# A change to a kernel

A Trainium2 kernel in raw Bass. Each change is traced through the code before it is run; then its result is given, and at the end why.

## The inputs

From the reference program:

~~~python
D_MODEL = 1024
BATCH = 1
SEQ = 256
DEPTH = 2
HEAD_DIM = 64
N_HEADS = D_MODEL // HEAD_DIM
A_HEADS = N_HEADS // 2
B_HEADS = N_HEADS - A_HEADS
B_KV_HEADS = max(1, B_HEADS // 4)
C_HEADS = N_HEADS
C_KV_HEADS = max(1, C_HEADS // 4)
MIX_WIDTH = N_HEADS * HEAD_DIM
A_PATTERNS = ((128, 1), (512, 4), (2048, 16))
A_BLOCK = 64
B_WINDOW = 128
B_BLOCK = 128
C_BLOCK = 128
GRID_W = 64
ROPE_THETA = 10000.0
ROPE_AXIS_DIM = HEAD_DIM // 2
ALIBI_MAX_BIAS = 8.0
RMS_EPS = 1e-6
MOE_GROUPS = 4
MOE_EXPERTS = 8
MOE_TOP_K = 2
MOE_D_FF = D_MODEL // 4
A_W = A_HEADS * HEAD_DIM
B_QW = B_HEADS * HEAD_DIM
B_KVW = B_KV_HEADS * HEAD_DIM
AB_SPLITS = (A_W, 2 * A_W, 3 * A_W, 3 * A_W + B_QW, 3 * A_W + B_QW + B_KVW)
AB_PROJ = 3 * A_W + B_QW + 2 * B_KVW
C_QW = C_HEADS * HEAD_DIM
C_KVW = C_KV_HEADS * HEAD_DIM
C_SPLITS = (C_QW, C_QW + C_KVW)
C_PROJ = C_QW + 2 * C_KVW
N_EVEN = (DEPTH + 1) // 2
N_ODD = DEPTH // 2
kernel_name = 'hybrid_dilated_window_axial_hmoe'
def setup_inputs(seed: int = 0) -> dict:
    key = jax.random.key(seed)
    ks = jax.random.split(key, 21)
    def nrm(k, shape, scale):
        return jax.random.normal(k, shape, jnp.float32) * scale
    def gain(k, shape):
        return 1.0 + 0.02 * jax.random.normal(k, shape, jnp.float32)
    return {
        'x': nrm(ks[0], (BATCH, SEQ, D_MODEL), 1.0),
        'mix_norm': gain(ks[1], (DEPTH, D_MODEL)),
        'ffn_norm': gain(ks[2], (DEPTH, D_MODEL)),
        'ab_w_in': nrm(ks[3], (N_EVEN, D_MODEL, AB_PROJ), D_MODEL ** -0.5),
        'a_q_norm': gain(ks[4], (N_EVEN, HEAD_DIM)),
        'a_k_norm': gain(ks[5], (N_EVEN, HEAD_DIM)),
        'b_q_norm': gain(ks[6], (N_EVEN, HEAD_DIM)),
        'b_k_norm': gain(ks[7], (N_EVEN, HEAD_DIM)),
        'b_sink': nrm(ks[8], (N_EVEN, B_HEADS), 0.5),
        'ab_w_out': nrm(ks[9], (N_EVEN, MIX_WIDTH, D_MODEL), MIX_WIDTH ** -0.5),
        'c_w_in': nrm(ks[10], (N_ODD, D_MODEL, C_PROJ), D_MODEL ** -0.5),
        'c_q_norm': gain(ks[11], (N_ODD, HEAD_DIM)),
        'c_k_norm': gain(ks[12], (N_ODD, HEAD_DIM)),
        'c_w_out': nrm(ks[13], (N_ODD, C_QW, D_MODEL), C_QW ** -0.5),
        'moe_group_w': nrm(ks[14], (DEPTH, D_MODEL, MOE_GROUPS), D_MODEL ** -0.5),
        'moe_group_b': nrm(ks[15], (DEPTH, MOE_GROUPS), 0.01),
        'moe_expert_w': nrm(ks[16], (DEPTH, MOE_GROUPS, D_MODEL, MOE_EXPERTS), D_MODEL ** -0.5),
        'moe_expert_b': nrm(ks[17], (DEPTH, MOE_GROUPS, MOE_EXPERTS), 0.01),
        'moe_w_gate': nrm(ks[18], (DEPTH, MOE_GROUPS, MOE_EXPERTS, D_MODEL, MOE_D_FF), D_MODEL ** -0.5),
        'moe_w_up': nrm(ks[19], (DEPTH, MOE_GROUPS, MOE_EXPERTS, D_MODEL, MOE_D_FF), D_MODEL ** -0.5),
        'moe_w_down': nrm(ks[20], (DEPTH, MOE_GROUPS, MOE_EXPERTS, MOE_D_FF, D_MODEL), MOE_D_FF ** -0.5),
    }
def setup_inputs(seed=0):
    import zlib
    import numpy as np
    out = dict(_drawn_inputs(seed))
    spreads = {}
    factors = {'a_q_norm': 4.461,
     'a_k_norm': 4.843,
     'b_q_norm': 4.103,
     'b_k_norm': 5.337,
     'c_q_norm': 6.049,
     'c_k_norm': 5.5,
     'moe_group_b': 4.681}
    for name, (base, spread) in spreads.items():
        noise = np.random.default_rng([zlib.crc32(name.encode()), seed]).standard_normal(out[name].shape)
        drawn = base * np.exp(spread * noise) if base else spread * noise
        out[name] = jnp.asarray(drawn.astype(out[name].dtype))
    for name, factor in factors.items():
        out[name] = (out[name] * factor).astype(out[name].dtype)
    return out
~~~

## The kernel

This version passes the check below. Parts that the changes do not touch are left out, as marked.

~~~python
from contextlib import ExitStack
import numpy as np
import concourse.bass as bass
from concourse import mybir
ALU = mybir.AluOpType
ACT = mybir.ActivationFunctionType
F32 = mybir.dt.float32
I32 = mybir.dt.int32
U32 = mybir.dt.uint32
AX = mybir.AxisListType.X
P = 128
D = 1024
SEQ = 256
NT = SEQ // P
NC = D // P
HD = 64
HEADS = 16
PAIRS = HEADS // 2
A_HEADS = B_HEADS = 8
GRID_W = 64
EPS = 1e-6
GROUPS, PER_GROUP = 4, 8
EXPERTS = GROUPS * PER_GROUP
DFF = 256
NR = GROUPS + EXPERTS
SLOTS = 32
ROUNDS = SEQ // SLOTS
BATCH = 4
BATCHES = EXPERTS // BATCH
HALF = 512
FAR = 1e30
UNIT = 2048
LOW, HIGH = 19, 4
STREAM = LOW + HIGH
SCRATCH = 1024
STAGE = BATCH
PER_BATCH = 3 * STAGE
PER_ROUND = 3 * EXPERTS
LOOP = 4
WIDE = 64
EXTRA_RING = 16
BEFORE_EXTRA = 4
SLABS = (9, 6)
OUTS = 4
S_GAIN = 0
S_IDENT = S_GAIN + 4 * NC
S_ONES = S_IDENT + P
S_HEADG = S_ONES + P
S_SINK = S_HEADG + 4
S_FIRST = S_SINK + B_HEADS
S_TRI = S_FIRST
S_IOTA = S_TRI + P
S_REV4 = S_IOTA + P
S_BASE = S_REV4 + GROUPS
S_GQ = S_BASE + EXPERTS
S_GK = S_GQ + HD
S_RW = S_GK + HD
S_RB = S_RW + 2 * NC * NR
S_FOUR = S_RB + 2 * NR
S_ALL = S_FOUR + SLOTS
def shape_constants():
    t = np.zeros((P, S_ALL), np.float32)
    t[:, S_IDENT:S_IDENT + P] = np.eye(P)
    t[:, S_TRI:S_TRI + P] = np.triu(np.ones((P, P)), 1)
    t[:, S_ONES:S_ONES + P] = 1.0
    t[:, S_FOUR:S_ALL] = np.tile(np.eye(SLOTS), (P // SLOTS, 1))
    t[:, S_IOTA:S_IOTA + P] = np.arange(1, P + 1)[None]
    t[:, S_REV4:S_REV4 + GROUPS] = np.float32(1.0e37) * np.arange(GROUPS, 0, -1)[None]
    t[:, S_BASE:S_BASE + EXPERTS] = SLOTS * np.arange(EXPERTS)[None] + 1
    return t
# ... lines 71 to 83 left out
def slope(i):
    return np.float32(2.0 ** (-8.0 * (i + 1) / HEADS))
def position_tables():
    q = (np.arange(NT)[None, :, None] * P + np.arange(P)[:, None, None])
    k = np.arange(SEQ)[None, None, :]
    dist = np.abs(q - k)
    count = (dist <= 64).astype(int)
    for window, dil in ((512, 4), (2048, 16)):
        count = count + ((dist % dil == 0) & (dist <= window // 2))
    walls = (np.where(count > 0, -np.log(np.maximum(count, 1)), FAR), np.where(dist <= 128, 0.0, FAR))
    t = [(slope(2 * (h % A_HEADS) + h // A_HEADS) * dist.astype(np.float32) + walls[h // A_HEADS].astype(np.float32))
         for h in range(HEADS)]
    return np.stack(t).astype(np.float32).reshape(HEADS, P, NT * SEQ)
SLAB_PLAN = [
    [("heads", 0, 0, 0), ("keys", 2, 0, 1), ("values", 4, 0, None),
     ("heads", 1, 2, 0), ("keys", 3, 2, 1), ("values", 5, 256, None),
     ("heads", 6, 4, 2), ("shared2", 8, 4, 3), ("heads", 7, 6, 2)],
    [("shared4", 4, 0, "k"), ("values", 5, 0, None),
     ("heads", 0, 0, "q"), ("heads", 1, 2, "q"), ("heads", 2, 4, "q"), ("heads", 3, 6, "q")],
]
def first_unit(layer, part):
    at = 0 if layer == 0 else SLABS[0] + OUTS + PER_ROUND
    return at + {"in": 0, "out": SLABS[layer], "experts": SLABS[layer] + OUTS}[part]
UNITS = first_unit(1, "experts") + PER_ROUND
PARTED = [first_unit(l, "experts") + j for l in range(2) for j in range(STAGE)]
FIRST_PART = UNIT // 4
def place_units():
    free = {s: (-1, None) for s in range(LOW)}
    loads = [-1] + [0] * STREAM
    where = []
    for layer in range(2):
        outs, experts = first_unit(layer, "out"), first_unit(layer, "experts")
        high = {s: (outs - 0.5, "heads") for s in range(LOW, LOW + HIGH)}
        high[STREAM] = (experts - 0.4, "stream")
        for n in range(first_unit(layer, "in"), experts + PER_ROUND):
            may = dict(free)
            if experts <= n < experts + PER_ROUND - LOW:
                may.update(high)
            s = min(may, key=lambda k: (may[k][0], k))
            loads[s] += 2 if may[s][1] in PARTED else 1
            where.append((s, loads[s], may[s][1]))
            seen = experts - 0.5 if outs <= n < experts else n
            (high if s >= LOW else free)[s] = (seen, n)
    return where
WHERE = place_units()
def hybrid_moe_kernel(nc, xT_d, small_d, bias_d, rope_d, ab_in, ab_out, c_in, c_out, gate_d, up_d, down_d, out_d):
    with ExitStack() as ctx:
        def sb(name, shape, dt=F32):
            return ctx.enter_context(nc.sbuf_tensor(name, shape, dt))
        def sem(name):
            return ctx.enter_context(nc.semaphore(name))
        low = [sb(f"ring{i}", [P, UNIT]) for i in range(LOW)]
        shared = sb("shared", [P, HIGH * UNIT])
        xT = sb("xT", [P, NC, SEQ])
        hT = sb("hT", [P, NC, SEQ])
        heads = sb("heads", [P, NC, SEQ])
        desk = sb("desk", [P, 2048])
        small = sb("small", [P, S_ALL])
# ... lines 142 to 165 left out
        banks = ctx.enter_context(nc.psum_tensor("banks", [P, 8, HALF], F32))
        def ring_of(n):
            s = WHERE[n][0]
            if s == STREAM:
                return xT[:, :, :].rearrange("p c t -> p (c t)")
            return low[s][:, :] if s < LOW else shared[:, (s - LOW) * UNIT:(s - LOW + 1) * UNIT]
# ... lines 172 to 183 left out
        VW = 640
# ... lines 185 to 210 left out
        last_scatter = [desk[:, at:at + SEQ] for at in (0, 256, 768, 1280)]
        r_e = desk[:, 1024:1536].rearrange("p (i t e) -> p i t e", i=8, t=NT)
        logit = desk[:, 1536:1536 + NT * NR].rearrange("p (t n) -> p t n", t=NT)
        tokens = hT[:, :, :].rearrange("p c t -> p (c t)").rearrange("p (t n) -> p t n", t=NT)
        gathered = heads[:, 0:4, :].rearrange("p c t -> p (c t)").rearrange("p (c s) -> p c s", c=NC)
        outputs = heads[:, 4:8, :].rearrange("p c t -> p (c t)")
        weighted4 = outputs.rearrange("p (t j n) -> p t j n", t=NT, j=BATCH)
        def bank(i):
            return banks[:, i, :]
        def bank2(i, a):
            return banks[:, i, :].rearrange("p (a b) -> p a b", a=a)
        UP_BANK = [0, 4]
        Y = [6, 7, 5, 1]
        s_gain = sem("gains_loaded")
        s_x = [sem(f"x_loaded{i}") for i in range(4)]
        s_w0 = [sem(f"first_slab_loaded{i}") for i in range(4)]
        s_small = sem("small_inputs_loaded")
        s_unit = [sem(f"unit_loaded{i}") for i in range(STREAM + 1)]
        s_rope = sem("rotations_loaded")
        s_used = sem("units_used")
        s_part = sem("first_parts_used")
        s_warm = sem("warm_up_ready")
        s_prep = sem("pool_prepared")
        s_pchain = sem("pool_chain")
        s_bias = [sem(f"bias_loaded{i}") for i in range(2)]
        s_dve = sem("dve_chain")
        s_h = sem("input_normalised")
        s_sqx = sem("squares_ready")
        s_presum = sem("squares_added")
        s_ms_ps = sem("square_sums_in_psum")
        s_rstd = sem("inverse_rms_ready")
        s_sqh = sem("head_squares")
        s_flat = sem("slab_normalised")
        s_slab = sem("slab_taken")
        s_val = sem("values_taken")
        s_hT_ps = sem("headT_in_psum")
        s_hT = sem("headT_ready")
# ... lines 248 to 284 left out
        class Signals:
            def __init__(self, name):
                self.unit = s_unit if name == "main" else [sem(f"extra_unit{i}") for i in range(EXTRA_RING)]
                self.used = s_used if name == "main" else sem("extra_units_used")
                self.slots = sem(name + "_slots_ready")
# ... lines 290 to 308 left out
        class Main:
            sig, slot = main, slot_main
            def __init__(self, layer):
                self.layer = layer
                self.unit0 = first_unit(layer, "experts")
                self.round = layer
            def index(self, step, place):
                return BATCHES * self.layer + place
            def weights(self, place, stage, j):
                return ring_of(self.unit0 + PER_BATCH * place + STAGE * stage + j)
            def arrived(self, eng, step, place, stage):
                for j in range(STAGE):
                    s, turn, _ = WHERE[self.unit0 + PER_BATCH * place + STAGE * stage + j]
                    eng.wait_ge(s_unit[s], 16 * turn)
            def used(self, step, place, stage):
                return self.unit0 + PER_BATCH * place + STAGE * (stage + 1)
        class Extra:
            sig, slot = extra, slot_extra
            def __init__(self, layer, rnd):
                self.layer = layer
                self.before = (ROUNDS - 1) * layer - 1 + rnd
                self.round = self.before
                self.turns = self.before * (PER_ROUND // EXTRA_RING) + 1
            def index(self, step, place):
                return self.before * BATCHES + 1 + (LOOP * step + place)
            def weights(self, place, stage, j):
                return low[(PER_BATCH * place + STAGE * stage + j) % EXTRA_RING][:, :]
            def arrived(self, eng, step, place, stage):
                for j in range(STAGE):
                    k = PER_BATCH * place + STAGE * stage + j
                    eng.wait_ge(extra.unit[k % EXTRA_RING],
                                16 * (k // EXTRA_RING + 1) + 16 * (LOOP * PER_BATCH // EXTRA_RING) * step + 16 * self.turns)
            def used(self, step, place, stage):
                return (PER_BATCH * place + STAGE * (stage + 1)) + LOOP * PER_BATCH * step + EXTRA_RING * self.turns
        PER_SLOTS = 5
        def after(eng, s, count):
            if not isinstance(count, int) or count > 0:
                eng.wait_ge(s, count)
        def start_signals(eng, per_batch):
            for s, count in per_batch:
                eng.sem_inc(s, count)
        def extra_rounds(eng, layer, one_round, counts):
            eng.wait_ge(s_most, layer + 1)
            most = eng.value_load(most_i[0:1, 0:1], min_val=0, max_val=SEQ)
            with eng.If(most > SLOTS):
# ... lines 354 to 359 left out
                eng.wait_ge(extra.combined, (ROUNDS - 1) * BATCHES * (layer + 1) + 1)
                eng.wait_ge(extra.used, (ROUNDS - 1) * PER_ROUND * (layer + 1) + EXTRA_RING)
                eng.wait_ge(extra.chain, 8 * ((ROUNDS - 1) * BATCHES * (layer + 1) + 1))
            with eng.Else():
                for s, count in counts:
                    eng.sem_inc(s, (ROUNDS - 1) * count)
        def per_round(per_batch):
            return [(s, BATCHES * count) for s, count in per_batch]
        def all_batches(eng, layer, batch, one_round, counts):
            rd = Main(layer)
            for b in range(BATCHES):
                if b == BEFORE_EXTRA:
                    extra_rounds(eng, layer, one_round, counts)
                batch(rd, 0, b)
        def loop_batches(eng, rd, batch):
            with eng.Fori(0, BATCHES // LOOP) as step:
                for place in range(LOOP):
                    batch(rd, step, place)
        def pair_place(layer, i):
            if layer == 1:
                return i // 2, (HD * (i // 2),) * 2
            if i < A_HEADS // 2:
                return i, (2 * HD * i, 2 * HD * i + HD)
            g = (2 * i - A_HEADS) // 4
            return 4 + g, (512 + HD * g,) * 2
        QK_SLAB = [[1, 4, 7, 8], [2, 3, 4, 5]]
        V_SLAB = [[2, 5, 7, 7], [1, 1, 1, 1]]
        SLAB_BANK = [[6, 7, 2, 6, 7, 6, 7, 6, 7], [2, 3, 6, 7, 6, 7]]
        NORM = [[(0, 1), (3, 4), (6, 7), (8,)], [(0,), (2,), (3,), (4,), (5,)]]
        def parts(slab, *which):
            return [("slab", slab, part) for part in which]
        def rows(*pieces):
            return [("project", cp, k) for cp, k in pieces]
        def each(what, *indices):
            return [(what, i, 0) for i in indices]
# ... lines 395 to 433 left out
        LAST_ROWS = (
            each("residual", 3) + rows((3, 0), (3, 1), (3, 2)) + each("turn_prob", 7) + rows((3, 3), (3, 4), (3, 5))
            + each("prob_values", 7) + rows((3, 6)))
        ORDER = [ORDER_0 + LAST_ROWS, ORDER_1 + LAST_ROWS]
        TURNS = [[], []]
# ... lines 439 to 444 left out
        def turns_before(layer, slab):
            return (len(TURNS[0]) if layer else 0) + sum(t[0] < slab for t in TURNS[layer])
        def norm_slabs_before(layer, slab):
            n = sum(k != "values" for k, *_ in SLAB_PLAN[0]) if layer else 0
            return n + sum(k != "values" for k, *_ in SLAB_PLAN[layer][:slab])
        NORMED = [(lay, s) for lay in range(2) for s in range(SLABS[lay]) if SLAB_PLAN[lay][s][0] != "values"]
        def values_before(layer, slab):
            n = sum(k in ("values", "shared2") for k, *_ in SLAB_PLAN[0]) if layer else 0
            return n + sum(k in ("values", "shared2") for k, *_ in SLAB_PLAN[layer][:slab])
        def slab_taken(eng, layer, s):
            if SLAB_PLAN[layer][s][0] == "values":
                eng.wait_ge(s_val, values_before(layer, s) + 1)
            else:
                eng.wait_ge(s_sqh, norm_slabs_before(layer, s) + 1)
        def head_rows(layer, s, k, part):
            which = part if SLAB_PLAN[layer][s][0] == "shared4" else k
            return normed[:, which, :].rearrange("p (t n) -> p t n", t=NT)
        def unnormed(layer, s):
            if layer == 0 and SLAB_PLAN[0][s][0] == "shared2":
                return halves
            buffers = normed if layer == 0 else unturned
            return buffers[:, norm_slabs_before(layer, s) % 2, :].rearrange("p (t n) -> p t n", t=NT)
        TOKEN_BANK = [[2, 3], [0, 4]]
        block = ctx.enter_context(nc.Block())
        @block.sync
        def _(sp):
            w0 = ab_in[0].rearrange("p (c n) -> p c n", c=NC)
            r0 = ring_of(0).rearrange("p (c n) -> p c n", c=NC)
            sp.dma_start(small[:, S_GAIN:S_FIRST], small_d[:, S_GAIN:S_FIRST]).then_inc(s_gain, 16)
            for i in range(4):
                sp.dma_start(r0[:, 2 * i:2 * i + 2, :], w0[:, 2 * i:2 * i + 2, :]).then_inc(s_w0[i], 16)
            def load(n, src):
                s, turn, was = WHERE[n]
                if was == "heads":
                    sp.wait_ge(s_att, PAIRS * (1 if n < first_unit(1, "in") else 2))
                elif was == "stream":
                    sp.wait_ge(s_logit_ps, 1 if n < first_unit(1, "in") else 2)
                elif was is not None:
                    sp.wait_ge(s_used, was + 1)
                sp.dma_start(ring_of(n), src).then_inc(s_unit[s], 16)
            def load_part(n, src, part):
                s, _, was = WHERE[n]
                cols = slice(0, FIRST_PART) if part == 0 else slice(FIRST_PART, UNIT)
                if part == 0:
                    sp.wait_ge(s_part, 1 if n < first_unit(1, "in") else 2)
                else:
                    sp.wait_ge(s_used, was + 1)
                sp.dma_start(ring_of(n)[:, cols], src[:, cols]).then_inc(s_unit[s], 16)
            for layer in range(2):
                if layer:
                    sp.wait_ge(s_used, 1 + max(n for n in range(first_unit(1, "in")) if LOW <= WHERE[n][0] < STREAM))
                    sp.dma_start(rope_all, rope_d[:, :]).then_inc(s_rope, 16)
                for s in range(layer == 0, SLABS[layer]):
                    load(first_unit(layer, "in") + s, (ab_in, c_in)[layer][s])
                    if layer == 0 and s == 2:
                        sp.dma_start(small[:, S_FIRST:S_ALL], small_d[:, S_FIRST:S_ALL]).then_inc(s_small, 16)
                        for u in extra.unit:
                            sp.sem_inc(u, 16)
                for s in range(OUTS):
                    load(first_unit(layer, "out") + s, (ab_out, c_out)[layer][s])
                weights = (gate_d, up_d, down_d)
                def expert_unit(k):
                    return weights[k % PER_BATCH // STAGE][layer, BATCH * (k // PER_BATCH) + k % STAGE]
                def load_round(rd):
                    sp.wait_ge(extra.used, EXTRA_RING * rd.turns)
                    for k in range(PER_ROUND):
                        if k >= EXTRA_RING:
                            sp.wait_ge(extra.used, EXTRA_RING * rd.turns + k - EXTRA_RING + 1)
                        e = BATCH * (k // PER_BATCH) + k % STAGE
                        sp.dma_start(low[k % EXTRA_RING][:, :], weights[k % PER_BATCH // STAGE][layer, e])\
                            .then_inc(extra.unit[k % EXTRA_RING], 16)
                for k in range(PER_ROUND):
                    if k == PER_BATCH * BEFORE_EXTRA:
                        extra_rounds(sp, layer, load_round, [(u, 16 * PER_ROUND // EXTRA_RING) for u in extra.unit])
                    n = first_unit(layer, "experts") + k
                    if WHERE[n][2] in PARTED:
                        if WHERE[n][2] == first_unit(layer, "experts"):
                            for part in range(2):
                                for j in range(STAGE):
# ... lines 524 to 526 left out
            for i in range(4):
                sp.wait_ge((s_fin_a, s_fin_v)[i % 2], i // 2 + 1)
                sp.dma_start(out_d[:, 2 * i:2 * i + 2, :], xT[:, 2 * i:2 * i + 2, :]).then_inc(s_done, 16)
            sp.wait_ge(s_done, 64)
        @block.gpsimd
        def _(pool):
            n = [0]
            def link(ins):
                n[0] += 1
                ins.then_inc(s_pchain, 1)
                pool.wait_ge(s_pchain, n[0])
            pool.wait_ge(s_gain, 16)
            G = nc.gpsimd
# ... lines 540 to 560 left out
        PREP_SINK, PREP_ROUTER, PREP_ROPE = 1, 3, 3 + 2 * NT * 3
        @block.tensor
        def _(pe):
            def slab_weights(layer, s):
                return ring_of(first_unit(layer, "in") + s).rearrange("p (c n) -> p c n", c=NC)
            def slab_arrived(layer, s):
                where, turn, _ = WHERE[first_unit(layer, "in") + s]
                pe.wait_ge(s_unit[where], 16 * turn)
            def open_slab(layer):
                if layer:
# ... lines 571 to 581 left out
            def sums(layer):
                pe.wait_ge(s_presum, layer + 1)
                if layer == 0:
                    pe.wait_ge(s_gain, 16)
                for t in range(NT):
                    ins = pe.matmul(bank(4)[:, t:t + 1], first_sq[:, t * P:(t + 1) * P], ones[:, 0:1],
                                    start=True, stop=True)
                ins.then_inc(s_ms_ps, 1)
            def slab(layer, s, part):
# ... lines 591 to 602 left out
                if part == 3:
                    ins.then_inc(s_used, 1)
            def turn(layer, s, half):
                done = turns_before(layer, s)
                k = norm_slabs_before(layer, s) % 2
# ... lines 608 to 655 left out
            def prob_values(layer, i):
                pe.wait_ge(s_pT, HEADS * layer + 2 * i + 2)
                pe.wait_ge(s_val, values_before(layer, V_SLAB[layer][i // 2] + 1))
                after(pe, s_att, PAIRS * layer + i)
                _, cols = pair_place(layer, i)
                for c in range(NT):
                    for r in range(2):
                        ins = pe.matmul(bank(4)[r * HD:(r + 1) * HD, 0:SEQ], values[:, c, cols[r]:cols[r] + HD],
                                        probT[:, r, c, :], start=(c == 0), stop=(c == NT - 1))
                ins.then_inc(s_pv_ps, 1)
            def residual(layer, cp):
                if cp != 2:
                    return
                pe.wait_ge(s_hT, turns_before(layer, SLABS[layer]))
                if layer == 0:
                    pe.wait_ge(s_x[cp], 16)
                pe.matmul(bank(Y[cp]), ident, xT[:, 2 * cp:2 * cp + 2, :].rearrange("p c t -> p (c t)"),
                          start=True, stop=False, skip_group_check=True)
            def project(layer, cp, k):
                n = first_unit(layer, "out") + k // 2
                if k == 0 and cp != 2:
                    pe.wait_ge(s_res, 3 * layer + (1, 2, 0, 3)[cp])
                pe.wait_ge(s_att, PAIRS * layer + k + 1)
                pe.wait_ge(s_unit[WHERE[n][0]], 16 * WHERE[n][1])
                w = ring_of(n).rearrange("p (c n) -> p c n", c=2)
                for c in (2 * cp, 2 * cp + 1):
                    ins = pe.matmul(bank2(Y[cp], 2)[:, c % 2, :], w[:, k % 2, c * P:(c + 1) * P], attT[:, k, :],
                                    start=False, stop=(k == PAIRS - 1 and c % 2 == 1), skip_group_check=True)
                if k == PAIRS - 1:
                    ins.then_inc(*((s_used, OUTS) if cp == 3 else (s_proj, 1)))
            def warm_up(b, src, count):
                for _ in range(count):
                    pe.matmul(bank(b)[:, 0:P], src, src, start=True, stop=True)
            def turn_tokens(layer, cp):
                pe.wait_ge((s_xv, s_xa)[cp % 2], 2 * layer + cp // 2 + 1)
                for t in range(NT):
                    for c in (2 * cp, 2 * cp + 1):
                        ins = pe.transpose(bank(TOKEN_BANK[c // 4][t])[:, c % 4 * P:(c % 4 + 1) * P],
                                           xT[:, c, t * P:(t + 1) * P], ident)
                    if cp % 2:
                        ins.then_inc(s_tt_ps, 1)
            def router(layer):
# ... lines 698 to 706 left out
                for c in range(NC):
                    wide = small[:, S_RW + (layer * NC + c) * NR:S_RW + (layer * NC + c) * NR + WIDE]
                    for t in range(NT):
                        ins = pe.matmul(bank(2)[:, t * WIDE:(t + 1) * WIDE], xT[:, c, t * P:(t + 1) * P], wide,
                                        start=(c == 0 and t == 0), stop=(c == NC - 1), skip_group_check=True)
                ins.then_inc(s_logit_ps, 1)
                pe.wait_ge(s_raw, NT * (layer + 1))
# ... lines 714 to 725 left out
                    ins = pe.matmul(bank(4)[:, 0:EXPERTS], ones, picked[:, t, :], start=(t == 0), stop=(t == NT - 1))
                ins.then_inc(s_count_ps, 1)
                warm_up(0, ident, 5)
            def turn_scatter(layer, g):
                pe.wait_ge(main.weighted, g + 1)
                for j in range(BATCH):
                    for t in range(NT):
                        ins = pe.transpose(bank2(2 + j // 2, 4)[:, 2 * (j % 2) + t, :], weighted4[:, t, j, :], ident)
                    if j % 2:
                        ins.then_inc(s_sct_ps, 1)
            def last_outputs(rd, g):
                pe.wait_ge(main.silu, g + 1)
                for k in range(2):
                    ins = pe.transpose(bank(4)[:, (2 + k) * P:(3 + k) * P], silu[:, k * P:(k + 1) * P], ident)
                ins.then_inc(main.turned, 1)
                warm_up(0, ident, 8)
                pe.wait_ge(s_sct_a, rd.layer + 1)
                pe.wait_ge(s_sct_v, rd.layer + 1)
                def arrived(stage, j):
                    n = rd.unit0 + PER_BATCH * (BATCHES - 1) + stage * STAGE + j
                    pe.wait_ge(s_unit[WHERE[n][0]], 16 * WHERE[n][1])
                    return ring_of(n)
                def up(j):
                    w = arrived(1, j).rearrange("p (c n) -> p c n", c=NC)
                    if j == 1:
                        pe.wait_ge(main.hiddenT, g + 1)
                    elif j >= 2:
                        pe.wait_ge(s_hidT, BATCH * rd.layer + j - 1)
                    for i in range(2):
                        for q in range(4):
                            ins = pe.matmul(bank(UP_BANK[j % 2])[q * SLOTS:(q + 1) * SLOTS, 0:DFF],
                                            gathered[:, 2 * q + i, j * SLOTS:(j + 1) * SLOTS], w[:, 2 * q + i, :],
                                            start=(i == 0), stop=(i == 1))
                    ins.then_inc(main.used, 1)
                def add_up(j):
                    pe.wait_ge(s_up, BATCH * rd.layer + j + 1)
                    for k in range(2):
                        ins = pe.matmul(bank(UP_BANK[j % 2])[:, DFF + k * SLOTS:DFF + (k + 1) * SLOTS],
                                        last_up[j % 2][:, k * P:(k + 1) * P], four, start=True, stop=True)
                    ins.then_inc(s_upT_ps, 1)
                def down(j):
                    w = arrived(2, j).rearrange("p (c n) -> p c n", c=2)
                    pe.wait_ge(s_hidT, BATCH * rd.layer + j + 1)
                    if j >= 2:
                        pe.wait_ge((s_out_a, s_out_v)[j % 2], 2 * rd.layer + 1)
                    for k in range(2):
                        for q in range(4):
                            ins = pe.matmul(bank2(2 + j % 2, 2)[q * SLOTS:(q + 1) * SLOTS, j // 2, :],
                                            hiddenT[:, k, j * SLOTS:(j + 1) * SLOTS], w[:, k, q * DFF:(q + 1) * DFF],
                                            start=(k == 0), stop=(k == 1))
                    ins.then_inc(s_down_ps, 1)
                def combine(j):
                    pe.wait_ge((s_out_a, s_out_v)[j % 2], 2 * rd.layer + j // 2 + 1)
                    for i in range(2):
                        for q in range(4):
                            rows = slice(q * SLOTS, (q + 1) * SLOTS)
                            ins = pe.matmul(bank2(Y[q], 2)[:, i, :],
                                            outputs[rows, j * DFF + i * P:j * DFF + (i + 1) * P], last_scatter[j][rows, :],
                                            start=False, stop=(j == BATCH - 1 and i == 1), skip_group_check=True)
                            if i == 0 and q == 0:
                                ins.then_inc(s_used, 1)
                            if j == BATCH - 1 and i == 1:
                                ins.then_inc(s_y, 1)
                for j in range(BATCH):
                    up(j)
                    warm_up(3, ident, 5 if j < BATCH - 1 else 3)
                    add_up(j)
                down(0)
                down(1)
                for j in range(BATCH):
                    combine(j)
                    if j + 2 < BATCH:
                        down(j + 2)
                pe.sem_inc(main.out_ps, 2)
            def batch(rd, step, place):
                sig, g = rd.sig, rd.index(step, place)
                last = sig is main and place == BATCHES - 1
                if sig is main and place == 0:
                    pe.wait_ge(s_tok, 4 * (rd.layer + 1))
                after(pe, sig.out_a, g)
                after(pe, sig.out_v, g)
                for t in range(NT):
                    pe.wait_ge(sig.onehot, NT * g + t + 1)
                    for c in range(NC):
                        ins = pe.matmul(bank(2 + c // 4)[:, c % 4 * P:(c % 4 + 1) * P], tokens[:, t, c * P:(c + 1) * P],
                                        onehot[:, 0, t, :], start=(t == 0 and c % 4 == 0), stop=(t == NT - 1),
                                        skip_group_check=True)
                        if t == NT - 1 and c % 4 == 3:
                            ins.then_inc(sig.gather_ps, 1)
                pe.wait_ge(s_most, rd.layer + 1)
                after(pe, sig.scatter, g)
                after(pe, sig.hidden, g)
                for stage in range(1 if last else 2):
                    rd.arrived(pe, step, place, stage)
                    for c in range(NC):
                        if stage == 0 and c % 4 == 0:
                            pe.wait_ge(sig.gather, 2 * g + c // 4 + 1)
                        for j in range(BATCH):
                            w = rd.weights(place, stage, j).rearrange("p (c n) -> p c n", c=NC)
                            ins = pe.matmul(bank((4, 0)[stage])[j * SLOTS:(j + 1) * SLOTS, 0:DFF],
                                            gathered[:, c, j * SLOTS:(j + 1) * SLOTS], w[:, c, :],
                                            start=(c == 0), stop=(c == NC - 1))
                        if sig is main and place == 0 and stage == 0 and (c + 1) * DFF == FIRST_PART:
                            ins.then_inc(s_part, 1)
                    ins.then_inc(sig.used, STAGE)
# ... lines 831 to 841 left out
                pe.wait_ge(sig.hiddenT, g + 1)
                rd.arrived(pe, step, place, 2)
                for half in range(2):
                    for k in range(2):
                        for j in range(BATCH):
                            w = rd.weights(place, 2, j).rearrange("p (c n) -> p c n", c=2)
                            ins = pe.matmul(bank(2 + half)[j * SLOTS:(j + 1) * SLOTS, :],
                                            hiddenT[:, k, j * SLOTS:(j + 1) * SLOTS],
                                            w[:, k, half * HALF:(half + 1) * HALF],
                                            start=(k == 0), stop=(k == 1))
                    ins.then_inc(sig.out_ps, 1)
# ... lines 853 to 862 left out
            def one_round(rd):
                loop_batches(pe, rd, batch)
# ... lines 865 to 891 left out
        def _(act):
            A = nc.scalar
            def begin(layer):
                for cp in range(4):
                    if layer == 0:
                        act.wait_ge(s_x[cp], 16)
                        src = xT[:, 2 * cp:2 * cp + 2, :].rearrange("p c t -> p (c t)")
                    else:
                        act.wait_ge(s_h, 4 * layer + cp + 1)
                        src = bank(Y[cp])
                        A.activation(xT[:, 2 * cp:2 * cp + 2, :].rearrange("p c t -> p (c t)"), src, ACT.Copy)
                    A.activation(first_sq[:, cp * HALF:(cp + 1) * HALF], src, ACT.Square).then_inc(s_sqx, 1)
            def values_of(layer, s):
                kind, _, col, _ = SLAB_PLAN[layer][s]
                ps = bank2(SLAB_BANK[layer][s], NT)
                first, cols = (col, ps) if kind == "values" else (512, ps[:, :, 2 * HD:4 * HD])
                act.wait_ge(s_used, first_unit(layer, "in") + s + 1)
                act.wait_ge(s_rstd, 2 * layer + 1)
                for t in range(NT):
                    ins = A.activation(values[:, t, first:first + cols.shape[-1]], cols[:, t, :],
                                       ACT.Copy, scale=rstd[:, t:t + 1])
                ins.then_inc(s_val, 1)
            def slab(layer, s):
                kind, _, _, _ = SLAB_PLAN[layer][s]
                if kind == "values":
                    if layer == 0:
                        values_of(layer, s)
                    return
                act.wait_ge(s_used, first_unit(layer, "in") + s + 1)
                ps = bank2(SLAB_BANK[layer][s], NT)
                if kind == "shared2":
# ... lines 923 to 930 left out
                A.activation(square[:, i % 2, 0:NT * w].rearrange("p (t n) -> p t n", t=NT), ps[:, :, 0:w],
                             ACT.Square).then_inc(s_sqh, 1)
            def take_heads(layer, s, half):
                i = turns_before(layer, s)
                for (ts, kind, tile, g, part) in TURNS[layer]:
# ... lines 936 to 960 left out
            def load_bias(h):
                act.dma_start(bias[:, h % 2, :, :].rearrange("p t k -> p (t k)"), bias_d[h]).then_inc(s_bias[h % 2], 16)
            def take_probT(layer, i):
                for r in range(2):
                    act.wait_ge(s_pT_ps, HEADS * layer + 2 * i + r + 1)
                    after(act, s_pv_ps, PAIRS * layer + i)
                    A.activation(probT[:, r, :, :], bank2(2 + r, NT), ACT.Copy).then_inc(s_pT, 1)
            def take_att(layer, i):
                act.wait_ge(s_pv_ps, PAIRS * layer + i + 1)
                A.activation(attT[:, i, :], bank(4)[:, 0:SEQ], ACT.Copy).then_inc(s_att, 1)
            def residual(layer, cp):
                if cp < 2:
                    slab_taken(act, layer, max(s for s in range(SLABS[layer]) if SLAB_BANK[layer][s] == Y[cp]))
                elif layer == 0:
                    act.wait_ge(s_sc, NT * HEADS)
                else:
                    act.wait_ge(s_p, HEADS * (layer + 1))
                A.activation(bank(Y[cp]), xT[:, 2 * cp:2 * cp + 2, :].rearrange("p c t -> p (c t)"), ACT.Copy)\
                    .then_inc(s_res, 1)
            def router(layer):
                def copy(cp):
                    A.activation(xT[:, 2 * cp:2 * cp + 2, :].rearrange("p c t -> p (c t)"), bank(Y[cp]), ACT.Copy)\
                        .then_inc(s_xa, 1)
                def squares(half, t):
                    n = 2 * half + t
                    act.wait_ge(s_tt_ps, 4 * layer + n + 1)
                    A.activation(sq[:, n * HALF:(n + 1) * HALF], bank(TOKEN_BANK[half][t]), ACT.Square,
                                 accum_out=token_ss[:, t, half:half + 1]).then_inc(s_ss, 1)
                act.wait_ge(s_proj, 3 * layer + 2)
                copy(1)
                act.wait_ge(s_used, first_unit(layer, "experts"))
                copy(3)
                for half, t in ((0, 1), (1, 0), (1, 1)):
# ... lines 994 to 1006 left out
            def last_outputs(rd, g):
# ... lines 1008 to 1012 left out
                for j in range(BATCH):
                    act.wait_ge(main.used, rd.used(0, BATCHES - 1, 0) + j + 1)
                    if j >= 2:
                        act.wait_ge(s_upT_ps, BATCH * layer + j - 1)
                    A.activation(last_up[j % 2], bank(UP_BANK[j % 2])[:, 0:DFF], ACT.Copy).then_inc(s_up, 1)
                for j in (0, 2):
                    act.wait_ge(s_down_ps, BATCH * layer + j + 1)
                    A.activation(outputs[:, j * DFF:(j + 1) * DFF], bank2(2, 2)[:, j // 2, :], ACT.Copy)\
                        .then_inc(s_out_a, 1)
                act.sem_inc(main.scatter, 1)
                act.sem_inc(main.out_a, 1)
            def batch(rd, step, place):
                sig, g = rd.sig, rd.index(step, place)
                act.wait_ge(sig.used, rd.used(step, place, 0))
                after(act, sig.hidden, g)
                A.activation(silu, bank(4)[:, 0:DFF], ACT.Silu).then_inc(sig.silu, 1)
                if sig is main and place == BATCHES - 1:
                    last_outputs(rd, g)
                    return
                act.wait_ge(sig.turned, g + 1)
                A.activation(hiddenT, bank2(4, 4)[:, 0:2, :], ACT.Copy).then_inc(sig.hiddenT, 1)
                A.activation(scatter, bank(4)[:, 2 * P:4 * P], ACT.Copy).then_inc(sig.scatter, 1)
                act.wait_ge(sig.out_ps, 2 * g + 1)
                A.activation(outputs[:, 0:HALF], bank(2), ACT.Copy).then_inc(sig.out_a, 1)
            def one_round(rd):
                loop_batches(act, rd, batch)
            def finish():
                for cp in (0, 2):
                    act.wait_ge(s_y, 4 + cp + 1)
                    A.activation(xT[:, 2 * cp:2 * cp + 2, :].rearrange("p c t -> p (c t)"), bank(Y[cp]), ACT.Copy)\
                        .then_inc(s_fin_a, 1)
# ... lines 1044 to 1074 left out
        def _(dve):
            n = [0]
            V = nc.vector
            def link(ins):
                n[0] += 1
                ins.then_inc(s_dve, 1)
                dve.wait_ge(s_dve, n[0])
            def inverse_root(y, v, k):
                half, cube = newton[:, 0, 0:k], newton[:, 1, 0:k]
                link(V.tensor_scalar(half.bitcast(I32), v.bitcast(I32), 1, None, ALU.logical_shift_right))
                link(V.tensor_scalar(y.bitcast(I32), half.bitcast(I32), -1.0, float(0x5f3759df), ALU.mult, ALU.add))
                for _ in range(3):
                    link(V.tensor_tensor(half, y, y, ALU.mult))
                    link(V.scalar_tensor_tensor(cube, half, -0.5, v, ALU.mult, ALU.mult))
                    link(V.scalar_tensor_tensor(y, cube, 1.5, y, ALU.add, ALU.mult))
            def mean_squares(layer):
                dve.wait_ge(s_ms_ps, layer + 1)
                link(V.tensor_scalar(mean[:, :], bank(4)[:, 0:NT], 1.0 / D, EPS, ALU.mult, ALU.add))
                link(V.tensor_scalar(head_eps[:, :], mean[:, :], HD * EPS, None, ALU.mult))
            def token_squares(layer):
                dve.wait_ge(s_tt_ps, 4 * layer + 1)
                V.tensor_copy(tokens[:, 0, 0:HALF], bank(TOKEN_BANK[0][0])).then_inc(s_raw, 1)
                dve.wait_ge(s_raw, NT * layer + 1)
                link(V.tensor_tensor_reduce(sq[:, 0:HALF], tokens[:, 0, 0:HALF], tokens[:, 0, 0:HALF], 1.0, 0.0,
                                            ALU.mult, ALU.add, token_ss[:, 0, 0:1]))
                dve.wait_ge(s_ss, 3 * layer + 1)
                V.tensor_copy(tokens[:, 1, 0:HALF], bank(TOKEN_BANK[0][1])).then_inc(s_raw, 1)
                dve.wait_ge(s_ss, 3 * (layer + 1))
                link(V.tensor_tensor(mean[:, :], token_ss[:, :, 0], token_ss[:, :, 1], ALU.add))
                link(V.tensor_scalar(mean[:, :], mean[:, :], 1.0 / D, EPS, ALU.mult, ALU.add))
            def inverse_rms():
                inverse_root(rstd[:, :], mean[:, :], NT)
                dve.sem_inc(s_rstd, 1)
# ... lines 1108 to 1173 left out
                    def quarter(v, b):
                        return v.rearrange("p (h a b j) -> p h a b j", a=2, b=2, j=16)[:, :, :, b, :]
# ... lines 1176 to 1218 left out
            def normalise_prob(layer, h):
                g, b = HEADS * layer + h, h % 2
                dve.wait_ge(s_p, g + 1)
                if layer == 0 and h >= A_HEADS:
                    link(V.tensor_tensor(rowsum[:, b, :], rowsum[:, b, :], sink_e[:, b, :], ALU.add))
                link(V.reciprocal(rowinv[:, b, :], rowsum[:, b, :]))
                for t in range(NT):
                    ins = V.tensor_scalar(prob[:, b, t, :], prob[:, b, t, :], rowinv[:, b, t:t + 1], None, ALU.mult)
                ins.then_inc(s_norm, 1)
            def flat(v):
                return v.rearrange("p i t -> p (i t)")
            def take_residual(layer):
                for cp in (0, 2):
                    dve.wait_ge(s_proj, 3 * layer + cp + 1)
                    V.tensor_copy(xT[:, 2 * cp:2 * cp + 2, :].rearrange("p c t -> p (c t)"), bank(Y[cp]))\
                        .then_inc(s_xv, 1)
            def router(layer):
                G = [r_g[:, i, :, :] for i in range(6)]
                E = [r_e[:, i, :, :] for i in range(8)]
                S = [r_s[:, i, :] for i in range(12)]
                rev4 = small[:, S_REV4:S_REV4 + GROUPS].unsqueeze(1).to_broadcast([P, NT, GROUPS])
                def over(s, k):
                    return s.unsqueeze(2).to_broadcast([P, NT, k])
# ... lines 1242 to 1277 left out
            def router_weights(layer):
                G5 = r_g[:, 5, :, :]
                S = [r_s[:, i, :] for i in range(12)]
                dve.wait_ge(s_re, 2 * layer + 2)
                link(V.tensor_reduce(S[7], G5, AX, ALU.add))
                link(V.tensor_scalar(S[8], S[6], 1.0, None, ALU.add))
                link(V.tensor_tensor(S[9], S[8], S[7], ALU.mult))
                link(V.reciprocal(weight[:, 0, :], S[9]))
                link(V.tensor_tensor(weight[:, 1, :], weight[:, 0, :], S[6], ALU.mult))
            def largest_count(layer):
                dve.wait_ge(s_count_ps, layer + 1)
                link(V.tensor_reduce(most_f[:, :], bank(4)[0:1, 0:EXPERTS], AX, ALU.max))
                V.tensor_copy(most_i[:, :], most_f[:, :]).then_inc(s_most, 1)
            def begin_round(rd):
                sig, links = rd.sig, [0]
                def then(ins):
                    links[0] += 1
                    ins.then_inc(sig.slots, 1)
                    dve.wait_ge(sig.slots, PER_SLOTS * rd.round + links[0])
# ... lines 1297 to 1309 left out
            def batch(rd, step, place):
# ... lines 1311 to 1350 left out
                if last:
# ... lines 1352 to 1354 left out
                    for j in range(BATCH):
                        dve.wait_ge(s_upT_ps, BATCH * rd.layer + j + 1)
                        at = slice(j * SLOTS, (j + 1) * SLOTS)
                        V.tensor_tensor(hiddenT[:, :, at],
# ... lines 1359 to 1361 left out
                    for j in (1, 3):
                        dve.wait_ge(s_down_ps, BATCH * rd.layer + j + 1)
                        V.tensor_copy(outputs[:, j * DFF:(j + 1) * DFF], bank2(3, 2)[:, j // 2, :]).then_inc(s_out_v, 1)
                    dve.sem_inc(sig.out_v, 1)
# ... lines 1366 to 1371 left out
            def one_round(rd):
                begin_round(rd)
                loop_batches(dve, rd, batch)
            def finish():
                for cp in (1, 3):
                    dve.wait_ge(s_y, 4 + cp + 1)
                    V.tensor_copy(xT[:, 2 * cp:2 * cp + 2, :].rearrange("p c t -> p (c t)"), bank(Y[cp]))\
                        .then_inc(s_fin_v, 1)
# ... lines 1380 to 1405 left out
def chunks_first(w):
    n, _, f = w.shape
    return np.ascontiguousarray(w.reshape(n, NC, P, f).transpose(0, 2, 1, 3)).reshape(n, P, NC * f)
def slabs_of(w, layer):
    cols = [col for _, col, _, _ in SLAB_PLAN[layer]]
    return chunks_first(np.stack([w[:, 256 * c:256 * c + 256] for c in cols]))
def rows_first(w, n):
    return np.ascontiguousarray(w.reshape(n, 2, P, D).transpose(0, 2, 1, 3)).reshape(n, P, 2 * D)
# ... lines 1414 to 1433 left out
def kernel(**inputs):
# ... lines 1435 to 1453 left out
    args = [nc.dram_tensor(name, a.shape, F32, kind="ExternalInput").ap() for name, a in arrays.items()]
    out = nc.dram_tensor("out_xT", (P, NC, SEQ), F32, kind="ExternalOutput").ap()
# ... lines 1456 to 1460 left out
~~~

## The check

Each version is built for the chip and then run in the instruction-level simulator with its race detector on. The run must end, and the outputs must be finite and agree with the reference within bounds. A version can fail by a data race, a semaphore race, a deadlock, NaN or inf, wrong values, a read of memory that it has not written, or a refusal by the build. The simulator fills memory that was never written with NaN and refuses most reads of bytes that still belong to an earlier tile.

## Change 1, to the kernel above

~~~diff
--- before.py
+++ after.py
@@ -107,6 +107,7 @@
 UNITS = first_unit(1, "experts") + PER_ROUND
 PARTED = [first_unit(l, "experts") + j for l in range(2) for j in range(STAGE)]
 FIRST_PART = UNIT // 4
+HALVED = [first_unit(l, "experts") + PER_ROUND - 1 for l in range(2)]
 def place_units():
     free = {s: (-1, None) for s in range(LOW)}
     loads = [-1] + [0] * STREAM
@@ -226,6 +227,7 @@
         s_w0 = [sem(f"first_slab_loaded{i}") for i in range(4)]
         s_small = sem("small_inputs_loaded")
         s_unit = [sem(f"unit_loaded{i}") for i in range(STREAM + 1)]
+        s_half = sem("last_unit_half_loaded")
         s_rope = sem("rotations_loaded")
         s_used = sem("units_used")
         s_part = sem("first_parts_used")
@@ -481,6 +483,11 @@
                     sp.wait_ge(s_logit_ps, 1 if n < first_unit(1, "in") else 2)
                 elif was is not None:
                     sp.wait_ge(s_used, was + 1)
+                if n in HALVED:
+                    for k in range(2):
+                        half = slice(k * D, (k + 1) * D)
+                        sp.dma_start(ring_of(n)[:, half], src[:, half]).then_inc((s_half, s_unit[s])[k], 16)
+                    return
                 sp.dma_start(ring_of(n), src).then_inc(s_unit[s], 16)
             def load_part(n, src, part):
                 s, _, was = WHERE[n]
@@ -741,9 +748,12 @@
                 warm_up(0, ident, 8)
                 pe.wait_ge(s_sct_a, rd.layer + 1)
                 pe.wait_ge(s_sct_v, rd.layer + 1)
-                def arrived(stage, j):
+                def arrived(stage, j, half=1):
                     n = rd.unit0 + PER_BATCH * (BATCHES - 1) + stage * STAGE + j
-                    pe.wait_ge(s_unit[WHERE[n][0]], 16 * WHERE[n][1])
+                    if n in HALVED and half == 0:
+                        pe.wait_ge(s_half, 16 * (rd.layer + 1))
+                    else:
+                        pe.wait_ge(s_unit[WHERE[n][0]], 16 * WHERE[n][1])
                     return ring_of(n)
                 def up(j):
                     w = arrived(1, j).rearrange("p (c n) -> p c n", c=NC)
@@ -764,11 +774,11 @@
                                         last_up[j % 2][:, k * P:(k + 1) * P], four, start=True, stop=True)
                     ins.then_inc(s_upT_ps, 1)
                 def down(j):
-                    w = arrived(2, j).rearrange("p (c n) -> p c n", c=2)
                     pe.wait_ge(s_hidT, BATCH * rd.layer + j + 1)
                     if j >= 2:
                         pe.wait_ge((s_out_a, s_out_v)[j % 2], 2 * rd.layer + 1)
                     for k in range(2):
+                        w = arrived(2, j, k).rearrange("p (c n) -> p c n", c=2)
                         for q in range(4):
                             ins = pe.matmul(bank2(2 + j % 2, 2)[q * SLOTS:(q + 1) * SLOTS, j // 2, :],
                                             hiddenT[:, k, j * SLOTS:(j + 1) * SLOTS], w[:, k, q * DFF:(q + 1) * DFF],
@@ -792,10 +802,12 @@
                     add_up(j)
                 down(0)
                 down(1)
-                for j in range(BATCH):
-                    combine(j)
-                    if j + 2 < BATCH:
-                        down(j + 2)
+                combine(0)
+                down(2)
+                combine(1)
+                combine(2)
+                down(3)
+                combine(3)
                 pe.sem_inc(main.out_ps, 2)
             def batch(rd, step, place):
                 sig, g = rd.sig, rd.index(step, place)
~~~

### Trace

1. The diff, hunk by hunk.
 - `HALVED`: a module list holding the last expert unit of each layer.
 - `s_half`: one new semaphore.
 - `load`: for a unit in `HALVED`, two DMAs of column ranges replace one. Part 0 increments `s_half`, part 1 increments `s_unit[s]`.
 - `arrived(stage, j, half=1)` in PE `last_outputs`: picks `s_half` or `s_unit`.
 - `down`: `arrived` moves inside the `k` loop, after the `s_hidT` and output waits.
 - The tail order becomes combine 0, down 2, combine 1, combine 2, down 3, combine 3. It touches PSUM banks 2 and 3, the `Y` banks 6, 7, 5, 1, and the semaphores `s_used`, `s_down_ps`, `s_out_a`, `s_out_v`, `s_y`.

2. Numbers. `PER_ROUND` is 96. In layer 0 `first_unit(0,"experts")` = 9 + 4 = 13, so `HALVED[0]` = 108. In layer 1 the base is 9 + 4 + 96 = 109, experts start at 109 + 6 + 4 = 119, so `HALVED[1]` = 214. PE computes `n = unit0 + 12*7 + stage*4 + j`; stage 2, j 3 gives 13 + 84 + 8 + 3 = 108, and 214 in layer 1. These match, and no other stage or j in this function reaches them. `first_unit` and `PER_ROUND` are both defined above the new line.

3. Does unit 108 go through `load`? The condition is `WHERE[n][2] in PARTED`, with PARTED = 13..16 and 119..122. The five high slots are offered only for `n < experts + 96 - 19`, so units 90..108 use the 19 low slots. Each takes the oldest low slot, so 108 takes the one most recently filled before unit 90, far beyond 16. It is therefore not parted, nor "heads" or "stream". The call itself sits in left-out lines 524 to 526. The printed `load` is the loader that splits a unit in `HALVED`.

4. Do the columns match? `load` writes `half = slice(k*1024, (k+1)*1024)` of a [128, 2048] slot. PE views the slot as `p (c n)` with c = 2, so `w[:, 0, :]` is columns 0..1023 and `w[:, 1, :]` is 1024..2047. With k = 0 the read lies wholly in the `s_half` DMA, with k = 1 in the `s_unit` DMA. The source is `down_d[layer, e]`, whose columns are sliced as `load_part` slices its source; each row run is 4 KiB and contiguous. `D` is the module constant 1024.

5. Could PE read a half that has not landed? Two DMAs on one queue are not ordered in completion, as the Trainium skill's DMA page states, and the k = 0 read comes before any wait for part 1. `down(3)`, which reads the first half ahead of the wait for the second, therefore needs both waits. At k = 0, `arrived(2, 3, 0)` waits `s_half >= 16*(layer+1)`; at k = 1, `arrived(2, 3, 1)` waits `s_unit[s] >= 16*turn`. Each precedes the matmuls of its half. For j = 0..2 both k values wait on the undivided unit's own `s_unit`. `up` calls `arrived(1, j)` with the default `half=1` and is unaffected.

6. Semaphore counts. `s_unit[s]` still rises 16 for unit 108, so `turn` for later loads of that slot holds. `s_half` has one increment of 16 per layer; layer 0 waits 16, layer 1 waits 32. Can layer 1's DMA satisfy layer 0's wait? SP issues it only after `s_used >= was + 1` for a layer 1 unit, which PE reaches long after `down(3)` of layer 0 passed its wait. Each 16 is one DMA's full set, so no partial count can mix. One extra semaphore is small against the 256 on the core, of which some are reserved; the exact total is not printed.

7. Slot reuse. A later DMA into slot s waits `s_used >= 109`. Which PE instruction raises that? `combine(j)` increments `s_used` on its first matmul, i = 0 and q = 0. Combines run 0, 1, 2, 3, so units 105..108 are credited in order. The last credit is in `combine(3)`, after `down(3)` in program order; PE matmuls start and complete in order, so both reads have finished. PE also waited on both DMAs, so an overwrite is ordered behind both writes. Is `combine(2)`'s credit for unit 107 too early, now that it precedes `down(3)`? `down(2)` ran before it, so the credit is true.

8. The reordered tail, run for layer 0.
 - `down(0)`, `down(1)`: `s_down_ps` = 2. ACT copies j = 0 from bank 2, `s_out_a` = 1; DVE copies j = 1 from bank 3, `s_out_v` = 1.
 - `combine(0)` waits `s_out_a` 1. `down(2)` waits `s_out_a` 1, writes bank 2's second half, `s_down_ps` = 3.
 - `combine(1)` waits `s_out_v` 1.
 - `combine(2)` waits `s_out_a` 2: ACT's j = 2 copy needs `s_down_ps` 3, already produced by `down(2)`. No need for `down(3)`, so no cycle.
 - `down(3)` waits `s_out_v` 1, writes bank 3, `s_down_ps` = 4. DVE's j = 3 copy waits 4, giving `s_out_v` = 2, which `combine(3)` awaits.
 In layer 1 every threshold gains 4 or 2, as the formulas do.

9. PSUM conflicts? While ACT reads bank 2 for j = 2, PE runs `combine(1)` on banks 6, 7, 5, 1, then waits. `down(3)` touches bank 3 only after DVE's j = 1 read; ACT is by then past bank 2, by `combine(2)`'s wait. During DVE's j = 3 read of bank 3, PE waits for it.

10. Accumulation. A stall now sits between k = 0 (`start=True`) and k = 1 in `down(3)`. The four q's occupy different 32-row quadrants of bank 3, and PE issues nothing else there meanwhile. By the Trainium skill's PSUM page, start clears written-bits rather than data, so bank 3's first half, already copied anyway, keeps its values. The `Y` sums still add j = 0, 1, 2, 3 in order with `start=False`, and `s_y` still fires at j = 3.

11. Could the load of 108 hang? Its `was` is at most unit 89, credited before the final stages. The second DMA has no extra wait. The left-out middle of `extra_rounds` is unchanged and does not use the new semaphore.

12. Weighing up: no fault was met. The riskiest access is the k = 0 read of the last down unit before its whole load is known, closed by `pe.wait_ge(s_half, 16 * (rd.layer + 1))` with matching columns. The second risk, `combine(2)` ahead of `down(3)`, closes on `s_down_ps` 3. The forecast is a pass.

Verdict before the run: it passes the check (chance of passing: 94 in 100).

### Result

The version passed the check. It also gave the right result on a Trainium2 chip.

## Why change 1 passed

A near version failed with a semaphore race:

~~~text
SemaphoreRace: PE (I-3757) waits for semaphore $127 unit_loaded17 >= 80, which can be met by SP (I-668) (incremented it to 80) and also by SP (I-669) (incremented it to 96): on hardware the wait may pass after either.
~~~

From that version to this one:

~~~diff
--- before.py
+++ after.py
@@ -122,5 +122,5 @@
                 may.update(high)
             s = min(may, key=lambda k: (may[k][0], k))
-            loads[s] += 2 if may[s][1] in PARTED or n in HALVED else 1
+            loads[s] += 2 if may[s][1] in PARTED else 1
             where.append((s, loads[s], may[s][1]))
             seen = experts - 0.5 if outs <= n < experts else n
@@ -228,4 +228,5 @@
         s_small = sem("small_inputs_loaded")
         s_unit = [sem(f"unit_loaded{i}") for i in range(STREAM + 1)]
+        s_half = sem("last_unit_half_loaded")
         s_rope = sem("rotations_loaded")
         s_used = sem("units_used")
@@ -486,5 +487,5 @@
                     for k in range(2):
                         half = slice(k * D, (k + 1) * D)
-                        sp.dma_start(ring_of(n)[:, half], src[:, half]).then_inc(s_unit[s], 16)
+                        sp.dma_start(ring_of(n)[:, half], src[:, half]).then_inc((s_half, s_unit[s])[k], 16)
                     return
                 sp.dma_start(ring_of(n), src).then_inc(s_unit[s], 16)
@@ -750,5 +751,8 @@
                 def arrived(stage, j, half=1):
                     n = rd.unit0 + PER_BATCH * (BATCHES - 1) + stage * STAGE + j
-                    pe.wait_ge(s_unit[WHERE[n][0]], 16 * (WHERE[n][1] - (n in HALVED) * (1 - half)))
+                    if n in HALVED and half == 0:
+                        pe.wait_ge(s_half, 16 * (rd.layer + 1))
+                    else:
+                        pe.wait_ge(s_unit[WHERE[n][0]], 16 * WHERE[n][1])
                     return ring_of(n)
                 def up(j):
~~~

The easiest place to break was the first half of the last down unit. SP now loads that unit with two DMAs into one slot, and PE reads the first 1024 columns before the whole unit is known to have landed. The Trainium skill's DMA page says that two DMAs on one queue are not ordered in completion, and PE reads the first half before it waits for the second, so here the first half needs its own evidence of arrival.

The code gives it: `.then_inc((s_half, s_unit[s])[k], 16)` puts the halves on different semaphores. PE waits `s_half, 16 * (rd.layer + 1)` for the first half and the unit's `s_unit` count for the second.

The near version put both halves on `s_unit[s]` and waited for 16 less than the full count. The message shows that wait: `unit_loaded17 >= 80`, met by I-668 (to 80) and by I-669 (to 96). These are the first and second half of unit 108: by `place_units` it goes to slot 17, and in the near version its count there is 6, so the full wait is 96 and the wait for the first half is 80. Passing at 80 would not say which half had arrived, so PE could read stale weights; no chip run of that read is shown.

In the passing version `s_half` gets one 16 per layer. Layer 1's increment cannot meet layer 0's wait, because SP issues that load only after a layer 1 unit is used.

The trace in hindsight. The forecast was right. Step 5 decided it, with the counts of step 6: each half has its own semaphore, and PE waits for each before it reads that half. The recount agrees: `HALVED` holds 13 + 95 = 108 and 119 + 95 = 214, and 13 + 84 + 8 + 3 = 108. Step 3 rested partly on the left-out lines that call the loader, and step 11 on the unseen middle of `extra_rounds`; the simulator run found no race or hang from either. The correct output on the chip was a separate run.

To carry over. When one load is split into two DMAs that can be in flight together and a reader waits for the first part alone, check that the parts increment different semaphores, since a lower count on a shared semaphore does not say which DMA landed.
